# A change to a kernel

A Trainium2 kernel in raw Bass for eight cores. Each change is traced through the code before it is run; then its result is given, and at the end why.

## The inputs

From the reference program:

~~~python
D_MODEL = 1024
BATCH = 8
SEQ = 2048
DEPTH = 1
DEC_BATCH = 16
DEC_SEQ = 32
CHUNK = 64
D_MIX = D_MODEL
D_CONV = D_MIX // 2
CONV_WIDTH = 31
CONV_BUF = CONV_WIDTH - 1
D_HGRN = D_MIX - D_CONV
HGRN_HEADS = 4
HGRN_DK = D_HGRN // HGRN_HEADS
HGRN_DV = D_HGRN // HGRN_HEADS
D_IN = 2 * D_CONV + 4 * D_HGRN
SPLITS = (D_CONV, 2 * D_CONV, 2 * D_CONV + D_HGRN, 2 * D_CONV + 2 * D_HGRN, 2 * D_CONV + 3 * D_HGRN)
N_MEM = 256
MEM_HEADS = 4
MEM_HEAD_DIM = D_MODEL // MEM_HEADS
D_FF = 2816
EPS = 1e-6
def setup_inputs(seed: int = 0) -> dict:
    key = jax.random.key(seed)
    ks = iter(jax.random.split(key, 40))
    def nrm(shape, scale):
        return jax.random.normal(next(ks), shape, jnp.float32) * scale
    def gain(shape):
        return 1.0 + nrm(shape, 0.02)
    return {
        'x_prompt': nrm((BATCH, SEQ, D_MODEL), 1.0),
        'x_sample': nrm((DEC_BATCH, DEC_SEQ, D_MODEL), 1.0),
        'mem_prompt': nrm((BATCH, N_MEM, D_MODEL), 1.0),
        'state_conv': nrm((DEPTH, DEC_BATCH, CONV_BUF, D_CONV), 0.5),
        'state_hgrn': nrm((DEPTH, DEC_BATCH, HGRN_HEADS, HGRN_DK, HGRN_DV), 0.5),
        'cache_mem_k': nrm((DEPTH, DEC_BATCH, N_MEM, MEM_HEADS, MEM_HEAD_DIM), 1.0),
        'cache_mem_v': nrm((DEPTH, DEC_BATCH, N_MEM, MEM_HEADS, MEM_HEAD_DIM), 1.0),
        'ffn1_norm': gain((DEPTH, D_MODEL)),
        'ffn1_w_gate': nrm((DEPTH, D_MODEL, D_FF), D_MODEL ** -0.5),
        'ffn1_w_up': nrm((DEPTH, D_MODEL, D_FF), D_MODEL ** -0.5),
        'ffn1_w_down': nrm((DEPTH, D_FF, D_MODEL), D_FF ** -0.5),
        'mix_norm': gain((DEPTH, D_MODEL)),
        'w_in': nrm((DEPTH, D_MODEL, D_IN), D_MODEL ** -0.5),
        'conv_dw': nrm((DEPTH, CONV_WIDTH, D_CONV), CONV_WIDTH ** -0.5),
        'conv_dw_b': nrm((DEPTH, D_CONV), 0.02),
        'conv_ln_g': gain((DEPTH, D_CONV)),
        'conv_ln_b': nrm((DEPTH, D_CONV), 0.02),
        'hgrn_lb': nrm((DEPTH + 1, D_HGRN), 0.1),
        'hgrn_norm': gain((DEPTH, HGRN_HEADS, HGRN_DV)),
        'w_out': nrm((DEPTH, D_MIX, D_MODEL), D_MIX ** -0.5),
        'mem_norm': gain((DEPTH, D_MODEL)),
        'mem_wk': nrm((DEPTH, D_MODEL, D_MODEL), D_MODEL ** -0.5),
        'mem_wv': nrm((DEPTH, D_MODEL, D_MODEL), D_MODEL ** -0.5),
        'xattn_norm': gain((DEPTH, D_MODEL)),
        'xattn_wq': nrm((DEPTH, D_MODEL, D_MODEL), D_MODEL ** -0.5),
        'xattn_wo': nrm((DEPTH, D_MODEL, D_MODEL), D_MODEL ** -0.5),
        'ffn2_norm': gain((DEPTH, D_MODEL)),
        'ffn2_w_gate': nrm((DEPTH, D_MODEL, D_FF), D_MODEL ** -0.5),
        'ffn2_w_up': nrm((DEPTH, D_MODEL, D_FF), D_MODEL ** -0.5),
        'ffn2_w_down': nrm((DEPTH, D_FF, D_MODEL), D_FF ** -0.5),
        'final_norm': gain((D_MODEL,)),
    }
~~~

## The kernel

This version passes the check below. Parts that the changes do not touch are left out, as marked.

~~~python
import numpy as np
from contextlib import ExitStack
import concourse.bass as bass
import concourse.mybir as mybir
from concourse.bass_utils import run_bass_kernel_spmd
F32 = mybir.dt.float32
BF16 = mybir.dt.bfloat16
AF = mybir.ActivationFunctionType
ALU = mybir.AluOpType
AX = mybir.AxisListType
D = 1024
KC = 8
# ... lines 13 to 16 left out
T = NPR + 2 * NSM
NT = 17
# ... lines 19 to 24 left out
FT = [[0, 1, 2, 3], [4, 5, 6, 7], [8, 9, 10, 11], [12, 13, 14], [15, 16]]
# ... lines 26 to 31 left out
    def wait_ge(self, sem, v):
        if v > self.had.get(sem.name, 0):
            self.had[sem.name] = v
            self.e.wait_ge(sem, v)
def rows_of(t):
    return 128 if t < 16 else 64
def build_nc():
# ... lines 39 to 45 left out
    x_in = din("x_in", [T, D])
# ... lines 47 to 75 left out
    with ExitStack() as st:
# ... lines 77 to 84 left out
        xres = sb("xres", [128, NT, D], F32)
# ... lines 86 to 143 left out
        ustg = [ustg0] + [xres[:, t, :].bitcast(BF16).rearrange("p (c f n) -> p c f n", c=4, f=4) for t in (7, 11)]
# ... lines 145 to 154 left out
        win = [xres[:, 2 * i:2 * i + 2, :].rearrange("p a b -> p (a b)").bitcast(BF16).rearrange("p (k f) -> p k f", k=KC)
               for i in (0, 1, 2, 3)]
        wout = xres[:, 8:12, :].rearrange("p a b -> p (a b)").bitcast(BF16).rearrange("p (c f) -> p c f", c=KC)
        qk0 = xres[:, 12:14, :].rearrange("p a b -> p (a b)").bitcast(BF16)
        qd = [qk0[:, 0:2048].rearrange("p (h n) -> p h n", h=4), at(50176, "qd1", [128, 4, 512], BF16)]
        kd = [qk0[:, 2048:4096].rearrange("p (h n) -> p h n", h=4), at(54272, "kd1", [128, 4, 512], BF16)]
        xr = [xres[:, 14 + i, :] for i in range(3)]
# ... lines 162 to 206 left out
        l_idf = sem("l_idf"); l_xt = [sem(f"l_xt{i}") for i in range(4)]; l_x = [sem(f"l_x{i}") for i in range(5)]; l_gb = sem("l_gb")
        l_wga = sem("l_wga"); l_wua = sem("l_wua")
        l_wg = [sem(f"l_wg{i}") for i in range(2)]
# ... lines 210 to 217 left out
        l_wq = sem("l_wq"); l_wo = sem("l_wo"); l_kv0 = sem("l_kv0"); l_kvs = sem("l_kvs"); l_cvs = sem("l_cvs")
        l_x2 = [sem(f"l_x2{i}") for i in range(4)]
        t_kvo = [sem("t_kvo0"), sem("t_kvo1")]; t_kv = sem("t_kv")
        t_x1 = [sem(f"t_x1{i}") for i in range(5)]; t_xg = [sem("t_xg0"), sem("t_xg1")]
        t_cvo = sem("t_cvo"); t_x2 = sem("t_x2"); t_S = sem("t_S"); t_y = [sem(f"t_y{i}") for i in range(4)]
        s_sq = sem("s_sq"); s_mh = sem("s_mh"); s_ms = sem("s_ms"); s_rs = sem("s_rs")
        s_xn = sem("s_xn"); s_xT = sem("s_xT"); s_xTc = sem("s_xTc"); s_idb = sem("s_idb")
        s_pg = sem("s_pg"); s_pu = sem("s_pu"); s_pd = sem("s_pd"); s_sg = sem("s_sg"); s_h = sem("s_h"); s_xa = sem("s_xa")
        s_kvd = sem("s_kvd"); s_kve = sem("s_kve"); s_toep = sem("s_toep")
        s_cv = sem("s_cv"); s_cg = sem("s_cg"); s_tn = sem("s_tn"); s_cu = sem("s_cu"); s_cue = sem("s_cue")
        s_hz = sem("s_hz"); s_hp = sem("s_hp"); s_hc = sem("s_hc"); s_halo = sem("s_halo")
        s_cvu = sem("s_cvu"); s_acc = sem("s_acc"); s_bs = sem("s_bs"); s_bg = sem("s_bg"); s_lr = sem("s_lr")
        s_yh = sem("s_yh"); s_yT = sem("s_yT"); s_ymc = sem("s_ymc"); s_cop = sem("s_cop"); s_cvo = sem("s_cvo")
        s_lb = sem("s_lb"); s_fc = sem("s_fc"); s_wog = sem("s_wog"); s_SbS = sem("s_SbS")
        s_grp = sem("s_grp"); s_vc = sem("s_vc"); s_gt = sem("s_gt"); s_qs = sem("s_qs")
        s_tf = sem("s_tf"); s_f = sem("s_f"); s_lf = sem("s_lf"); s_gc = sem("s_gc")
        s_eg = sem("s_eg"); s_egn = sem("s_egn"); s_egl = sem("s_egl"); s_qd = sem("s_qd"); s_kd = sem("s_kd")
        s_kT = sem("s_kT"); s_kTc = sem("s_kTc"); s_AT = sem("s_AT"); s_ATm = sem("s_ATm"); s_P = sem("s_P")
        s_U = sem("s_U"); s_S = sem("s_S"); s_Sb = sem("s_Sb"); s_o = sem("s_o"); s_osq = sem("s_osq"); s_rso = sem("s_rso")
        s_yy = sem("s_yy"); s_hT = sem("s_hT"); s_hTc = sem("s_hTc"); s_res = sem("s_res")
        s_qc = sem("s_qc"); s_sc = sem("s_sc"); s_mx = sem("s_mx"); s_nmx = sem("s_nmx")
        s_ex = sem("s_ex"); s_rr = sem("s_rr"); s_Pn = sem("s_Pn"); s_pt = sem("s_pt"); s_PTc = sem("s_PTc")
        s_pv = sem("s_pv"); s_oT = sem("s_oT"); s_ares = sem("s_ares")
        s_y = sem("s_y")
        ITEMS = [(gi, b) for gi in range(len(FG)) for b in range(5)]
        NI = len(ITEMS)
        U = [0]
        DN = [0]
        for gi_, b_ in ITEMS:
            U.append(U[-1] + FG[gi_][1])
            DN.append(DN[-1] + 2 * len(FT[b_]))
        XA = DN[-1]
        UA = U[-1]
        KVS = {7: 0, 8: 1, 9: 2, 10: 3, 12: 4, 13: 5, 14: 6, 15: 7, 16: 8, 17: 9, 19: 10, 20: 11, 22: 12, 23: 13}
        TOEP = {17: [6], 18: [7], 19: [8], 20: [9], 21: [10], 22: [11], 23: [12],
                24: [0, 1], 25: [2, 3], 26: [4, 5], 27: [13, 14], 28: [15]}
        GSEQ = []
        for u_ in range(-7, 17):
            if 0 <= u_ + 3 <= 16:
                GSEQ += [("v", u_ + 3), ("g", u_ + 3)]
            if 0 <= u_ + 7 <= 19:
                GSEQ += [("q", u_ + 7), ("f", u_ + 7)]
            if u_ in (15, 16):
                GSEQ += [("aq", 4 * (u_ - 15) + c_) for c_ in range(4)]
            if 0 <= u_ <= 16:
                GSEQ += [("out", 2 * u_), ("out", 2 * u_ + 1)]
        QPLAN = {0: [(1, 0), (1, 1), (1, 2)], 1: [(1, 3), (1, 4), (1, 5)], 2: [(1, 6), (1, 7)]}
        for a_ in range(3, 15):
            b_ = 2 + (a_ - 3) // 4
            QPLAN[a_] = [(b_, 2 * ((a_ - 3) % 4)), (b_, 2 * ((a_ - 3) % 4) + 1)]
        for a_ in range(-1, 18):
            GSEQ += [("aq", 8 * b_ + c_) for b_, c_ in QPLAN.get(a_, [])]
            if 1 <= a_:
                GSEQ += [("wo", 2 * (a_ - 1)), ("wo", 2 * (a_ - 1) + 1)]
        GPOS = {kg: i for i, kg in enumerate(GSEQ)}
        def made(kind, m):
            return GPOS[(kind, m)] + 1
        ANORM = {-1: [6, 7], 1: [8, 9], 2: [10, 11], 3: [12], 4: [13], 5: [14], 6: [15], 7: [16]}
        def xg_h(i):
            hb = i // 4
            return (xgH[hb % 2], 512) if hb < 4 else (xgS, 64)
        def sp(e):
            w = Waits(e)
            def gain(n, src):
                w.wait_ge(s_xn, n)
                e.dma_start(out=gb[:], in_=src.partition_broadcast(128)).then_inc(l_gb, 16)
            e.dma_start(out=idf[:], in_=ident_d).then_inc(l_idf, 16)
            for t in range(4):
                e.dma_start(out=xres[:, t, :], in_=x_in[t * 128:(t + 1) * 128, :]).then_inc(l_xt[t], 16)
                if t == 0:
# ... lines 288 to 296 stand in the diff
            w.wait_ge(l_wd[1], 16)
            e.dma_start(out=memt[:], in_=mem_in.rearrange("(t p) d -> p t d", p=128)).then_inc(l_mem, 16)
            for tt, dd in ((lb2, lb2_d), (gn, gn_d)):
                e.dma_start(out=tt[:], in_=dd).then_inc(l_sm, 16)
            for tt, dd in ((clg, clg_d), (clb, clb_d)):
                e.dma_start(out=tt[:], in_=dd).then_inc(l_sm, 16)
            gain(NBMEM, n_mem)
            gain(NBMIX, n_mix)
            for s in range(4):
                mt, dh = s // 2, s % 2
                w.wait_ge(s_kve, s + 1)
                e.dma_start(out=mv_out[mt * 128:(mt + 1) * 128, dh * 512:(dh + 1) * 512], in_=kvo[s % 2][:]).then_inc(t_kvo[s % 2], 16)
            e.dma_start(out=v0d, in_=kb[:]).then_inc(t_kv, 16)
            for s in range(4, 8):
                mt, dh = (s - 4) // 2, s % 2
                w.wait_ge(s_kve, s + 1)
                e.dma_start(out=mk_out[mt * 128:(mt + 1) * 128, dh * 512:(dh + 1) * 512], in_=kvo[s % 2][:]).then_inc(t_kvo[s % 2], 16)
            for i in range(3):
                w.wait_ge(s_kve, 10 + 2 * i)
                e.dma_start(out=ktd[i], in_=ktst[:]).then_inc(t_kv, 16)
            for b in range(4):
                n0, n = FB[b]
                w.wait_ge(s_xa, DN[26 + b])
                e.dma_start(out=x1d[n0:n0 + n, :].rearrange("(t p) d -> p t d", p=128),
                            in_=xres[:, FT[b][0]:FT[b][-1] + 1, :]).then_inc(t_x1[b], 16)
            w.wait_ge(s_xa, XA)
            e.dma_start(out=x1d[1920:2048, :], in_=xres[:, 15, :]).then_inc(t_x1[4], 16)
            e.dma_start(out=x1d[2048:2112, :], in_=xres[0:64, 16, :]).then_inc(t_x1[4], 16)
            w.wait_ge(s_pd, XA)
            e.dma_start(out=cbB[:], in_=cb_d.partition_broadcast(128)).then_inc(l_ch, 16)
            w.wait_ge(s_hz, 2)
            for i in range(2):
                e.dma_start(out=hist[i][2:32, :], in_=st_conv[i]).then_inc(l_ch, 16)
            def xg_store(b):
                w.wait_ge(s_xTc, NBMIX + 4 * b + 4)
                e.dma_start(out=xnd[b], in_=xgC[b % 2][:]).then_inc(t_xg[b % 2], 16)
            def xg_load(b):
                w.wait_ge(t_xg[b % 2], 32)
                e.dma_start(out=xgH[b % 2][:], in_=xnd[b]).then_inc(l_xg[b % 2], 16)
            xg_store(0)
            for b in range(4):
                w.wait_ge(s_cu, 4 * b + 4)
                if b >= 2:
                    w.wait_ge(s_cvu, 4 * (b - 1))
                    w.wait_ge(s_halo, b)
                for p in range(4):
                    for cq in range(4):
                        e.dma_start(out=ubuf[b % 2][p * 32:(p + 1) * 32, cq::4, 8:136],
                                    in_=ustg[USTG[b]][cq * 32:(cq + 1) * 32, :, p, :]).then_inc(l_ub[b % 2], 16)
                if b < 3:
                    xg_store(b + 1)
                if b == 2:
                    w.wait_ge(s_toep, 16)
                    e.dma_start(out=tri64[:], in_=tri64_d).then_inc(l_tri, 16)
                    e.dma_start(out=tri32[:], in_=tri32_d).then_inc(l_tri, 16)
                    e.dma_start(out=rstS[:], in_=rst32_d).then_inc(l_rst, 16)
                    w.wait_ge(s_cg, 12)
                    xg_load(0)
                    gain(NBATT, n_xattn)
                    w.wait_ge(t_x1[4], 32)
                    w.wait_ge(t_x1[3], 16)
                    for h in range(3):
                        e.dma_start(out=xr[h], in_=w_out[512 + h * 128:640 + h * 128, :]).then_inc(l_wog[h], 16)
            w.wait_ge(s_cg, 20)
            e.dma_start(out=rstP[:], in_=rst64_d).then_inc(l_rst, 16)
            xg_load(1)
            w.wait_ge(s_cu, 20)
            for p in range(4):
                for cq in range(4):
# ... lines 366 to 369 left out
            def xr_load(t):
                e.dma_start(out=xr[(t + 1) % 3][0:rows_of(t), :],
                            in_=x1d[t * 128:t * 128 + rows_of(t), :]).then_inc(l_xr[(t + 1) % 3], 16)
# ... lines 373 to 382 left out
            def x2_load(b):
                e.dma_start(out=xres[:, 4 * b:4 * b + 4, :],
# ... lines 385 to 415 left out
            e.dma_start(out=xres[:, 12:14, :], in_=x2d[1536:1792, :].rearrange("(t p) d -> p t d", p=128)).then_inc(l_x2[3], 16)
# ... lines 417 to 423 left out
            for t in range(NT):
                w.wait_ge(s_y, t + 1)
                e.dma_start(out=y_out[t * 128:t * 128 + rows_of(t), :], in_=yb[t % 4][0:rows_of(t), :]).then_inc(t_y[t % 4], 16)
# ... lines 427 to 432 left out
        def pool(e):
# ... lines 434 to 440 left out
            def rstds(nb, t0, t1):
                for t in range(t0, t1):
                    rows = rows_of(t)
                    rstd_of_rows(nb + t, t, rows)
# ... lines 445 to 453 left out
            def ffn_first(p, views, part):
                _, wgs, wus, wds = ffn_mem[p][:4]
                wg_v, wu_v, wd_v = views
                if part == 0:
                    e.dma_start(out=wgs[0][:, :, 0:256], in_=wg_v[:, :, 0:256]).then_inc(l_wga, 16)
                    e.dma_start(out=wus[0][:, :, 0:256], in_=wu_v[:, :, 0:256]).then_inc(l_wua, 16)
                elif part == 1:
                    e.dma_start(out=wgs[0][:, :, 256:512], in_=wg_v[:, :, 256:512]).then_inc(l_wg[0], 16)
# ... lines 462 to 464 left out
            def ffn_group(p, views, gi):
# ... lines 466 to 471 left out
                e.dma_start(out=wgs[s][:, :, 0:gf * 128], in_=wg_v[:, :, f0 * 128:(f0 + gf) * 128]).then_inc(l_wg[s], 16)
# ... lines 473 to 482 left out
            w.wait_ge(l_wg[0], 16)
            ffn_first(0, v1, 2)
            rstds(NBF1, 4, 8)
            w.wait_ge(l_x[2], 16)
# ... lines 487 to 531 left out
            w.wait_ge(s_xn, NBMIX + 8)
# ... lines 533 to 538 left out
            w.wait_ge(s_xn, NBMIX + 12)
# ... lines 540 to 560 left out
            def o_root(t):
                rows = rows_of(t)
# ... lines 563 to 584 left out
                if u + 5 <= 19:
                    egl_copy(u + 5)
                if u == 14:
                    rstds(NBATT, 0, 4)
                if u == 16:
                    rstds(NBATT, 4, 8)
            w.wait_ge(s_yy, 17)
            w.wait_ge(s_o, 17)
            for i in range(2):
                e.dma_start(out=Vt[1 + i][:], in_=cv_in[i].rearrange("(t p) d -> p t d", p=128)).then_inc(l_cvs, 16)
            v2 = ffn_views(w2g, w2u, w2d)
            rstds(NBATT, 8, 17)
            w.wait_ge(s_grp, made("aq", 31))
            ffn_first(1, v2, 0)
            ffn_first(1, v2, 1)
            w.wait_ge(t_S, 48)
            w.wait_ge(s_ares, 2)
            ffn_first(1, v2, 2)
            rstds(NBF2, 0, 4)
            w.wait_ge(s_ares, 34)
            ffn_group(1, v2, 1)
            rstds(NBF2, 4, NT)
            for gi in range(2, 6):
                ffn_group(1, v2, gi)
            rstds(NBFIN, 0, NT)
        def pe(e):
            w = Waits(e)
            def norm_T(n, rows=128):
                w.wait_ge(s_idb, 1)
                w.wait_ge(s_xn, n + 1)
                w.wait_ge(s_xTc, n)
                for k in range(KC):
                    mm = e.transpose(out=BF[:, k * 128:k * 128 + rows], in_=xnb[n % 2][0:rows, k * 128:(k + 1) * 128],
                                     identity=idb[0:rows, 0:rows])
                mm.then_inc(s_xT, 1)
            def kv_step(s):
                w.wait_ge(s_xTc, NBMIX)
                w.wait_ge(s_kve, s)
                if s < 8:
                    w.wait_ge(l_wkv, 16 if s < 4 else 32)
                    mt, dh = (s % 4) // 2, s % 2
                    for k in range(KC):
                        mm = e.matmul(B0[:, :], lhsT=mnT[:, k, mt * 128:(mt + 1) * 128], rhs=wkv[:, k, dh * 512:(dh + 1) * 512],
                                      start=(k == 0), stop=(k == KC - 1))
                else:
                    if s >= 10:
                        w.wait_ge(l_ck, 16 * ((s - 10) // 2 + 1))
                    for k in range(KC):
                        mm = e.transpose(out=BF[:, k * 128:(k + 1) * 128], in_=kb[:, s % 2, k * 128:(k + 1) * 128], identity=idb[:])
                mm.then_inc(s_kvd, 1)
            def ffn(p):
                xnT, wgs, wus, wds, sg, hT = ffn_mem[p]
                nb = (NBF1, NBF2)[p]
                def gate_up(i):
                    gi, b = ITEMS[i]
                    gf = FG[gi][1]
                    s = gi % 2
                    n = FB[b][1]
                    nxt = FT[b + 1] if gi == 0 and b < 4 else []
                    k_w = 16 * (3 * p + gi // 2 + 1)
                    w.wait_ge(s_xTc, nb + FT[b][-1] + 1)
                    for fi in range(2 if p == 0 and i == 0 else 0, gf):
                        u = p * UA + U[i] + fi
                        if gi == 0 and fi < 2:
                            w.wait_ge(l_wga, 16 * (p + 1))
                        else:
                            w.wait_ge(l_wg[s], k_w)
                        w.wait_ge(s_sg, u - 1)
                        for k in range(KC):
                            mm = e.matmul(pg[u % 2][:, 0:n], lhsT=wgs[s][:, k, fi * 128:(fi + 1) * 128], rhs=xnT[b][:, k, :],
# ... lines 655 to 661 stand in the diff
                            w.wait_ge(l_wu[s], k_w)
                        w.wait_ge(s_h, u - 1)
                        for k in range(KC):
# ... lines 665 to 671 stand in the diff
                            norm_T(NBMIX + fi)
                def down(i):
                    gi, b = ITEMS[i]
                    gf = FG[gi][1]
                    s = gi % 2
                    d = p * XA + DN[i]
                    w.wait_ge(l_wd[s], 16 * (3 * p + gi // 2 + 1))
                    w.wait_ge(s_h, p * UA + U[i + 1])
                    for ti, t in enumerate(FT[b]):
                        rows = rows_of(t)
                        for dh in range(2):
                            w.wait_ge(s_xa, d - 2)
                            for fi in range(gf):
                                mm = e.matmul(pd[d % 3][0:rows, :], lhsT=hT[i % 2][:, fi, ti * 128:ti * 128 + rows],
                                              rhs=wds[s][:, fi, dh * 512:(dh + 1) * 512], start=(fi == 0), stop=(fi == gf - 1))
                            mm.then_inc(s_pd, 1)
                            d += 1
                def start_up():
                    for h in range(2):
                        c = 256 * h
                        for t in (2 * h, 2 * h + 1):
                            norm_T(NBF1 + t)
                        w.wait_ge(s_xTc, 2 * h + 2)
                        for fi in range(2):
                            w.wait_ge(l_wga, 16)
                            for k in range(KC):
                                mm = e.matmul(pg[fi][:, c:c + 256], lhsT=wgs[0][:, k, fi * 128:(fi + 1) * 128],
                                              rhs=xnT[0][:, k, c:c + 256], start=(k == 0), stop=(k == KC - 1))
                            if h == 1:
                                mm.then_inc(s_pg, 1)
                            w.wait_ge(l_wua, 16)
                            for k in range(KC):
                                mm = e.matmul(pu[fi][:, c:c + 256], lhsT=wus[0][:, k, fi * 128:(fi + 1) * 128],
                                              rhs=xnT[0][:, k, c:c + 256], start=(k == 0), stop=(k == KC - 1))
                            if h == 1:
                                mm.then_inc(s_pu, 1)
                if p == 0:
                    start_up()
                gate_up(0)
                for i in range(NI):
                    if i + 1 < NI:
                        gate_up(i + 1)
                    down(i)
                    if p == 0 and i in (5, 6):
                        norm_T(NBMEM + i - 5)
                    if p == 0 and i in KVS:
                        kv_step(KVS[i])
            def y_T(b, cc):
                w.wait_ge(s_yh, 4 * b + 4)
                w.wait_ge(s_ymc, 4 * b + cc)
                w.wait_ge(s_hc, 2)
                for p in range(4):
                    mm = e.matmul(B7[:, :].rearrange("q (n f) -> q f n", f=4)[:, p, :], lhsT=yh[:, p, cc * 128:(cc + 1) * 128], rhs=idb[:],
                                  start=True, stop=True)
                mm.then_inc(s_yT, 1)
            def y_T_sample():
                w.wait_ge(s_yh, 20)
                w.wait_ge(s_ymc, 16)
                for cc in range(4):
                    for p in range(4):
                        mm = e.matmul(B7[:, cc * 64:(cc + 1) * 64].rearrange("q (s n f) -> q f n s", s=2, f=4)[:, p, :, :],
                                      lhsT=yh[0:16, p, cc * 128:(cc + 1) * 128],
                                      rhs=idb[0:16, 0:16].rearrange("q (n s) -> q n s", s=2), start=True, stop=True)
                mm.then_inc(s_yT, 1)
            def pairs(b, ccs):
                n = MN[b]
                xg = xgC[b % 2] if b < 4 else xgS
                w.wait_ge(s_xTc, NBMIX + min(NT, 4 * b + 4))
                w.wait_ge(l_winc, 32)
                for cc in ccs:
# ... lines 742 to 759 left out
                    if t < NT:
                        norm_T(NBMIX + t, rows_of(t))
# ... lines 762 to 837 left out
            def h_tokens(kind, part, t):
                b = t // 4
                rows = rows_of(t)
# ... lines 841 to 861 left out
            def k_T(t):
                b, lo, rows = t // 4, (t % 4) * 128, rows_of(t)
# ... lines 864 to 869 left out
            def h_scores(t):
                b, lo, rows = t // 4, (t % 4) * 128, rows_of(t)
# ... lines 872 to 887 left out
            def h_o(t):
                b, lo, rows = t // 4, (t % 4) * 128, rows_of(t)
# ... lines 890 to 908 left out
            def h_yT(u, norms):
                rows = rows_of(u)
# ... lines 911 to 917 left out
            def h_out(u, dh):
                rows = rows_of(u)
# ... lines 920 to 941 left out
            def h_slot(u):
# ... lines 943 to 961 left out
                if u == 14:
                    w.wait_ge(s_hTc, 15)
                    norm_T(NBATT)
                    norm_T(NBATT + 1)
# ... lines 966 to 970 left out
                if u == 14:
                    norm_T(NBATT + 2)
                    norm_T(NBATT + 3)
                if u == 16:
                    w.wait_ge(s_hTc, 17)
                    norm_T(NBATT + 4)
                    norm_T(NBATT + 5)
# ... lines 978 to 980 left out
            def scores(a):
                lc, rows, b = (a % 4) * 128, rows_of(a), a // 4
# ... lines 983 to 1003 left out
            def p_T(a, norms):
                rows = rows_of(a)
# ... lines 1006 to 1012 left out
            def p_v(a):
                rows = rows_of(a)
# ... lines 1015 to 1034 left out
            def attn_o(t, dh):
                rows = rows_of(t)
# ... lines 1037 to 1043 left out
            def a_slot(a):
# ... lines 1045 to 1058 left out
                if len(nn) > 0:
                    if 0 <= a <= 16:
                        w.wait_ge(s_PTc, a + 1)
                    norm_T(nn[0], 64 if nn[0] == NBATT + 16 else 128)
# ... lines 1063 to 1068 left out
                if len(nn) > 1:
                    norm_T(nn[1])
# ... lines 1071 to 1077 left out
            pairs(3, range(4))
            y_T(1, 0)
            pairs(4, (0, 1))
            conv_unit(2, 0)
            y_T(1, 1)
            pairs(4, (2, 3))
            y_T(1, 2)
            h_slot(-7)
            y_T(1, 3)
            conv_unit(2, 1)
            conv_unit(2, 2)
            h_slot(-6)
            conv_unit(2, 3)
            h_slot(-5)
            for j in range(4):
                conv_unit(3, j)
                y_T(2, j)
            h_slot(-4)
            conv_unit(4, 0)
            y_T(3, 0)
            conv_unit(4, 1)
            y_T(3, 1)
            conv_unit(4, 2)
            conv_out(0)
            y_T(3, 2)
            conv_unit(4, 3)
            y_T(3, 3)
            h_slot(-3)
            y_T_sample()
            conv_out(1)
            h_slot(-2)
            conv_out(2)
            for u in range(-1, 17):
                h_slot(u)
            for a in range(-1, 18):
                a_slot(a)
            w.wait_ge(s_ares, 34)
            w.wait_ge(s_ex, 68)
            w.wait_ge(s_oT, 34)
            ffn(1)
        def act(e):
            w = Waits(e)
            def square(n, t):
                rows = rows_of(t)
                w.wait_ge(s_sq, n)
                e.activation(out=sqj[0:rows, :], in_=xres[0:rows, t, :], func=AF.Square, scale=1.0 / 32.0,
                             accum_out=ss[0:rows, t:t + 1]).then_inc(s_sq, 1)
            def norm_copy(n, dst, rows=128):
                w.wait_ge(s_xT, n + 1)
                e.copy(out=dst, in_=BF[:, 0:1024].rearrange("p (k t) -> p k t", k=KC)[:, :, 0:rows]).then_inc(s_xTc, 1)
            def xT_slice(xnT, t):
                b = [b for b in range(5) if t in FT[b]][0]
                lo = (t - FT[b][0]) * 128
                return xnT[b][:, :, lo:lo + rows_of(t)]
            def kv_evict(s):
                w.wait_ge(s_kvd, s + 1)
                if s < 8:
                    mt, dh = (s % 4) // 2, s % 2
                    w.wait_ge(t_kvo[s % 2], 16 * (s // 2))
                    if s == 4:
                        w.wait_ge(t_kv, 16)
                    e.copy(out=kvo[s % 2][:], in_=B0[:, :])
                    e.copy(out=kb[:, mt, dh * 512:(dh + 1) * 512], in_=B0[:, :]).then_inc(s_kve, 1)
                else:
                    w.wait_ge(t_kv, 16 + 16 * ((s - 8) // 2))
                    e.copy(out=ktst[:, :, (s % 2) * 128:(s % 2) * 128 + 128],
                           in_=BF[:, 0:1024].rearrange("p (k t) -> p k t", k=KC)).then_inc(s_kve, 1)
            def ffn(p):
                xnT, wgs, wus, wds, sg, hT = ffn_mem[p]
# ... lines 1147 to 1153 stand in the diff
                if p == 0:
                    sq(0)
                    sq(1)
                    cp(0)
                    sq(2)
                    cp(1)
                    sq(3)
                    cp(2)
                    cp(3)
                for i, (gi, b) in enumerate(ITEMS):
                    n = FB[b][1]
                    nxt = FT[b + 1] if gi == 0 and b < 4 else []
                    for fi in range(FG[gi][1]):
                        u = p * UA + U[i] + fi
# ... lines 1168 to 1177 stand in the diff
                            w.wait_ge(s_xa, DN[25] + 2 * fi + 2)
                            square(NBMIX + fi, fi)
                        if p == 0 and i == 28 and fi >= 1:
                            norm_copy(NBMIX + fi - 1, xgC[0][:, :, (fi - 1) * 128:fi * 128])
                        if p == 0 and i == 29 and fi == 0:
                            norm_copy(NBMIX + 3, xgC[0][:, :, 384:512])
                    if p == 0 and i == 4:
                        w.wait_ge(l_mem, 16)
                        for mt in range(2):
                            w.wait_ge(s_sq, NBMEM + mt)
                            e.activation(out=sqj[:], in_=memt[:, mt, :], func=AF.Square, scale=1.0 / 32.0,
                                         accum_out=mss[:, mt:mt + 1]).then_inc(s_sq, 1)
                    if p == 0 and i - 1 in (5, 6):
                        norm_copy(NBMEM + i - 6, mnT[:, :, (i - 6) * 128:(i - 5) * 128])
                    if p == 0 and i - 1 in KVS:
                        kv_evict(KVS[i - 1])
                    if p == 0 and i == 29:
                        w.wait_ge(s_xa, DN[27])
                        for t in range(4, 8):
                            square(NBMIX + t, t)
                    if p == 1 and i > 25:
                        final_squares(i - 1)
                if p == 1:
                    final_squares(NI - 1)
            def final_squares(i):
                for k, t in enumerate(FT[ITEMS[i][1]]):
                    w.wait_ge(s_xa, XA + DN[i] + 2 * k + 2)
                    square(NBFIN + t, t)
            def tanh_gate(b, cc):
                i, n = 4 * b + cc, MN[b]
                w.wait_ge(s_cg, i + 1)
                if i >= 2:
                    w.wait_ge(s_cu, i - 1)
                if i >= 14:
                    w.wait_ge(s_cue, i - 13)
                e.activation(out=tnc[i % 2][:, 0:n], in_=(B3, B4)[i % 2][:, 0:n], func=AF.Tanh, scale=0.5).then_inc(s_tn, 1)
            def mix_copy(t):
                b, lo = t // 4, (t % 4) * 128
                if b < 4:
                    if b >= 2:
                        w.wait_ge(t_xg[b % 2], 16)
                    norm_copy(NBMIX + t, xgC[b % 2][:, :, lo:lo + 128])
                else:
                    norm_copy(NBMIX + t, xgS[:], 64)
            def ymc_out(b, cc):
                w.wait_ge(s_yT, 4 * b + cc + 1)
                w.wait_ge(l_sm, 64)
                e.activation(out=ymc[:, cc, 512 * b:512 * b + 512], in_=B7[:, :], func=AF.Silu,
                             bias=clb[:, cc:cc + 1], scale=clg[:, cc:cc + 1]).then_inc(s_ymc, 1)
            def ymc_sample():
                w.wait_ge(s_yT, 17)
                for cc in range(4):
                    e.activation(out=ymc[:, cc, 2048:2112], in_=B7[:, cc * 64:(cc + 1) * 64], func=AF.Silu,
                                 bias=clb[:, cc:cc + 1], scale=clg[:, cc:cc + 1]).then_inc(s_ymc, 1)
            def conv_slot(b):
                def sq(cc):
                    t = 4 * b + 8 + cc
                    if t < NT:
                        w.wait_ge(s_xa, XA)
                        square(NBMIX + t, t)
                def cp(cc):
                    t = 4 * b + 4 + cc
                    if t < NT:
                        mix_copy(t)
                for cc in range(4):
                    tanh_gate(b, cc)
                    cp(cc)
                    sq(cc)
                if b == 2:
# ... lines 1247 to 1253 left out
            def h_slot(u):
                t = u + 1
                i7, i6, i5 = u + 7, u + 6, u + 5
                if 0 <= t <= 16:
                    rows = rows_of(t)
# ... lines 1259 to 1275 left out
                if 0 <= u + 3 <= 16:
                    v, rows = u + 3, rows_of(u + 3)
# ... lines 1278 to 1315 left out
                if 0 <= t <= 16:
                    rows = rows_of(t)
# ... lines 1318 to 1355 left out
            def exps(a):
                rows = rows_of(a)
# ... lines 1358 to 1365 left out
            def pT_copy(a):
                rows = rows_of(a)
# ... lines 1368 to 1384 left out
                    attn_copy(nn[0])
                if 11 <= a <= 14:
                    norm_copy(NBF2 + a - 11, ffn_mem[1][0][0][:, :, (a - 11) * 128:(a - 10) * 128])
                if len(nn) > 1:
                    attn_copy(nn[1])
                for t in ANORM.get(a + 1, []):
                    if a + 1 >= 0:
                        w.wait_ge(l_x2[t // 4 if t < 14 else 3], 16)
                        w.wait_ge(s_res, 34)
                        square(NBATT + t, t)
                if 10 <= a <= 13:
                    w.wait_ge(s_ares, 2 * (a - 10) + 2)
                    square(NBF2 + a - 10, a - 10)
            ffn(0)
            for b in range(4):
                conv_slot(b)
            w.wait_ge(s_lb, 1)
            e.activation(out=th[:], in_=lbd[:], func=AF.Tanh, scale=0.5).then_inc(s_lb, 1)
            ymc_out(1, 0)
            tanh_gate(4, 0)
            tanh_gate(4, 1)
            ymc_out(1, 1)
            tanh_gate(4, 2)
            tanh_gate(4, 3)
            ymc_out(1, 2)
            h_slot(-7)
            ymc_out(1, 3)
            h_slot(-6)
            h_slot(-5)
            for cc in range(4):
                ymc_out(2, cc)
            h_slot(-4)
            ymc_out(3, 0)
            ymc_out(3, 1)
            cvo_copy(0)
            ymc_out(3, 2)
            ymc_out(3, 3)
            h_slot(-3)
            ymc_sample()
            cvo_copy(1)
            h_slot(-2)
            cvo_copy(2)
            for u in range(-1, 17):
                h_slot(u)
            for a in range(-1, 18):
                a_slot(a)
            ffn(1)
        def dve(e):
            w = Waits(e)
            def norm_scale(n, t, gains):
                rows = rows_of(t)
                w.wait_ge(s_rs, n + 1)
                w.wait_ge(l_gb, 16 * gains)
                w.wait_ge(s_xT, n - 1)
                e.scalar_tensor_tensor(out=xnb[n % 2][0:rows, :], in0=xres[0:rows, t, :], scalar=rstd[0:rows, t:t + 1], in1=gb[0:rows, :],
                                       op0=ALU.mult, op1=ALU.mult).then_inc(s_xn, 1)
            def toep_build(cb):
                w.wait_ge(l_wl, 32)
                w.wait_ge(s_kvd, 8)
                if not 6 <= cb <= 12:
                    w.wait_ge(s_kvd, 14)
                    w.wait_ge(t_kv, 64)
                    w.wait_ge(t_kvo[0], 64)
                    w.wait_ge(t_kvo[1], 64)
                e.tensor_tensor(out=toep[:, cb, :, :], in0=wl[:, cb, :].unsqueeze(2).to_broadcast([128, 34, 32]),
                                in1=sel[:, :].unsqueeze(1).to_broadcast([128, 34, 32]), op=ALU.mult).then_inc(s_toep, 1)
            def ffn(p):
                xnT, wgs, wus, wds, sg, hT = ffn_mem[p]
                nb = (NBF1, NBF2)[p]
# ... lines 1454 to 1460 stand in the diff
                        scale(t)
                def hidden(i):
                    gi, b = ITEMS[i]
                    n = FB[b][1]
                    nxt = FT[b + 1] if gi == 0 and b < 4 else []
                    for fi in range(FG[gi][1]):
                        u = p * UA + U[i] + fi
                        w.wait_ge(s_sg, u + 1)
                        w.wait_ge(s_pu, u + 1)
# ... lines 1470 to 1476 stand in the diff
                            norm_scale(NBMIX + fi - 2, fi - 2, 3)
                        if p == 0 and i == 28 and fi < 2:
                            norm_scale(NBMIX + fi + 2, fi + 2, 3)
                        if p == 1 and i >= 27:
                            final_scale(i - 2, fi)
                    if p == 0 and i in (5, 6):
                        mt = i - 5
                        n = NBMEM + mt
                        w.wait_ge(s_rs, n + 1)
                        w.wait_ge(l_gb, 32)
                        w.wait_ge(s_xT, n - 1)
                        e.scalar_tensor_tensor(out=xnb[n % 2][:], in0=memt[:, mt, :], scalar=mrs[:, mt:mt + 1], in1=gb[:],
                                               op0=ALU.mult, op1=ALU.mult).then_inc(s_xn, 1)
                def final_scale(i, k):
                    tl = FT[ITEMS[i][1]]
                    if k < len(tl):
                        t = tl[k]
                        rows = rows_of(t)
                        w.wait_ge(l_gb, 16 * 6)
                        w.wait_ge(s_rs, NBFIN + t + 1)
                        if t >= 4:
                            w.wait_ge(t_y[t % 4], 16 * (t // 4))
                        e.scalar_tensor_tensor(out=yb[t % 4][0:rows, :], in0=xres[0:rows, t, :], scalar=rstd[0:rows, t:t + 1], in1=gb[0:rows, :],
                                               op0=ALU.mult, op1=ALU.mult).then_inc(s_y, 1)
                def residual(i):
                    gi, b = ITEMS[i]
                    d = p * XA + DN[i]
                    for t in FT[b]:
                        rows = rows_of(t)
                        for dh in range(2):
                            w.wait_ge(s_pd, d + 1)
                            if gi >= 1:
                                w.wait_ge(s_xa, d - 33)
                            e.scalar_tensor_tensor(out=xres[0:rows, t, dh * 512:(dh + 1) * 512], in0=pd[d % 3][0:rows, :], scalar=0.5,
                                                   in1=xres[0:rows, t, dh * 512:(dh + 1) * 512], op0=ALU.mult, op1=ALU.add).then_inc(s_xa, 1)
                            d += 1
                hidden(0)
                for i in range(NI):
                    if i + 1 < NI:
                        hidden(i + 1)
                    residual(i)
                    if p == 0:
                        for cb in TOEP.get(i, []):
                            toep_build(cb)
                if p == 1:
                    for i in (NI - 2, NI - 1):
                        for k in range(4):
                            final_scale(i, k)
            def mix_scale(t):
                if t < NT:
                    w.wait_ge(s_xa, XA)
                    norm_scale(NBMIX + t, t, 3)
            def glu(b, cc):
                i = 4 * b + cc
                bank = (B1, B2)[i % 2]
                tn = tnc[i % 2]
                w.wait_ge(s_cv, i + 1)
                w.wait_ge(s_tn, i + 1)
                if b < 4:
                    if b == 1:
                        w.wait_ge(t_x1[1], 16)
                        w.wait_ge(s_xn, NBMIX + 8)
                    if b == 2:
                        w.wait_ge(l_ub[0], 256)
                    if b == 3:
                        w.wait_ge(t_x1[2], 16)
                        w.wait_ge(s_xn, NBMIX + 12)
                    if b == 3:
                        e.scalar_tensor_tensor(out=uext[:, cc, :], in0=tn[:, 482:512], scalar=1.0, in1=bank[:, 482:512],
# ... lines 1546 to 1619 left out
            def h_res(u, dh):
                rows = rows_of(u)
# ... lines 1622 to 1626 left out
            def h_mask(t):
                rows = rows_of(t)
# ... lines 1629 to 1635 left out
            def h_y(u):
                rows = rows_of(u)
# ... lines 1638 to 1664 left out
            def h_yTc(u):
                rows = rows_of(u)
# ... lines 1667 to 1734 left out
            def maxima(a):
                rows = rows_of(a)
# ... lines 1737 to 1748 left out
            def normalize(a):
                rows = rows_of(a)
# ... lines 1751 to 1759 left out
            def o_copy(a, hb):
                rows = rows_of(a)
# ... lines 1762 to 1766 left out
            def attn_res(t, dh):
                rows = rows_of(t)
                bank = GBANK[GPOS[("wo", 2 * t + dh)] % 3]
                w.wait_ge(s_grp, made("wo", 2 * t + dh))
                e.tensor_tensor(out=xres[0:rows, t, dh * 512:(dh + 1) * 512], in0=bank[0:rows, :],
                                in1=xres[0:rows, t, dh * 512:(dh + 1) * 512], op=ALU.add).then_inc(s_ares, 1)
# ... lines 1773 to 1868 left out
def make_in_maps(inp):
# ... lines 1870 to 1885 left out
    for b in range(N_CORES):
        m = dict(shared)
        m["x_in"] = np.ascontiguousarray(np.concatenate(
# ... lines 1889 to 1912 left out
~~~

## The check

Each version is built for the chip and then run in the instruction-level simulator with its race detector on. The run must end, and the outputs must be finite and agree with the reference within bounds. A version can fail by a data race, a semaphore race, a deadlock, NaN or inf, wrong values, a read of memory that it has not written, or a refusal by the build. The simulator fills memory that was never written with NaN and refuses most reads of bytes that still belong to an earlier tile.

## Change 1, to the kernel above

~~~diff
--- before.py
+++ after.py
@@ -288,9 +288,13 @@
                     gain(0, n_ffn1)
             for g in range(1, 4):
                 if g == 1:
-                    w.wait_ge(l_wua, 16)
-                else:
-                    w.wait_ge(l_x[g - 1], 16)
+                    w.wait_ge(l_wg[0], 16)
+                    for t in range(4):
+                        e.dma_start(out=xres[:, 4 + t, :], in_=x_in[512 + t * 128:640 + t * 128, :]).then_inc(l_xt[t], 16)
+                    continue
+                w.wait_ge(l_xt[3], 32)
+                if g == 3:
+                    w.wait_ge(l_x[2], 16)
                 e.dma_start(out=xres[:, 4 * g:4 * g + 4, :],
                             in_=x_in[g * 512:(g + 1) * 512, :].rearrange("(t p) d -> p t d", p=128)).then_inc(l_x[g], 16)
             e.dma_start(out=xres[0:64, 16, :], in_=x_in[2048:2112, :]).then_inc(l_x[4], 16)
@@ -655,7 +659,8 @@
                                           start=(k == 0), stop=(k == KC - 1))
                         mm.then_inc(s_pg, 1)
                         if fi == 3 and len(nxt) >= 3:
-                            norm_T(nb + nxt[2], rows_of(nxt[2]))
+                            j = 1 if p == 0 and i == 0 else 2
+                            norm_T(nb + nxt[j], rows_of(nxt[j]))
                         if gi == 0 and fi < 2:
                             w.wait_ge(l_wua, 16 * (p + 1))
                         else:
@@ -665,7 +670,7 @@
                             mm = e.matmul(pu[u % 2][:, 0:n], lhsT=wus[s][:, k, fi * 128:(fi + 1) * 128], rhs=xnT[b][:, k, :],
                                           start=(k == 0), stop=(k == KC - 1))
                         mm.then_inc(s_pu, 1)
-                        for j in ((), (0,), (1,), (3,))[fi] if p == 1 or i > 0 else ((), (), (0, 1), (3,))[fi]:
+                        for j in ((), (0,), (1,), (3,))[fi] if p == 1 or i > 0 else ((), (), (0,), (2, 3))[fi]:
                             if j < len(nxt):
                                 norm_T(nb + nxt[j], rows_of(nxt[j]))
                         if p == 0 and i == 28:
@@ -1147,7 +1152,7 @@
                 nb = (NBF1, NBF2)[p]
                 def sq(t):
                     if p == 0:
-                        w.wait_ge(l_xt[t] if t < 4 else l_x[t // 4], 16)
+                        w.wait_ge(l_xt[t % 4] if t < 8 else l_x[t // 4], 32 if 4 <= t < 8 else 16)
                     square(nb + t, t)
                 def cp(t):
                     norm_copy(nb + t, xT_slice(xnT, t), rows_of(t))
@@ -1168,10 +1173,10 @@
                         w.wait_ge(s_pg, u + 1)
                         w.wait_ge(s_h, u - 1)
                         e.activation(out=sg[u % 2][:, 0:n], in_=pg[u % 2][:, 0:n], func=AF.Silu).then_inc(s_sg, 1)
-                        for j in ((0, 1), (2, 3), (), ())[fi]:
+                        for j in ((0, 1), (2, 3), (), ())[fi] if p == 1 or i > 0 else ((), (0, 1), (2, 3), ())[fi]:
                             if j < len(nxt):
                                 sq(nxt[j])
-                        for j in ((), (0,), (1,), (2, 3))[fi]:
+                        for j in ((), (0,), (1,), (2, 3))[fi] if p == 1 or i > 0 else ((), (), (0,), (1, 2, 3))[fi]:
                             if j < len(nxt):
                                 cp(nxt[j])
                         if p == 0 and i == 27:
@@ -1454,7 +1459,7 @@
                 gains = (1, 5)[p]
                 def scale(t):
                     if p == 0:
-                        w.wait_ge(l_xt[t] if t < 4 else l_x[t // 4], 16)
+                        w.wait_ge(l_xt[t % 4] if t < 8 else l_x[t // 4], 32 if 4 <= t < 8 else 16)
                     norm_scale(nb + t, t, gains)
                 if p == 0:
                     for t in range(4):
@@ -1470,7 +1475,7 @@
                         if i >= 2:
                             w.wait_ge(s_pd, p * XA + DN[i - 1])
                         e.tensor_tensor(out=hT[i % 2][:, fi, 0:n], in0=sg[u % 2][:, 0:n], in1=pu[u % 2][:, 0:n], op=ALU.mult).then_inc(s_h, 1)
-                        for j in ((0, 1), (2,), (3,), ())[fi]:
+                        for j in ((0, 1), (2,), (3,), ())[fi] if p == 1 or i > 0 else ((), (0, 1), (2,), (3,))[fi]:
                             if j < len(nxt):
                                 scale(nxt[j])
                         if p == 0 and i == 27 and fi >= 2:
~~~

### Trace

1. The hunks in order.
 - `sp`, g=1: the gate becomes `l_wg[0]` ≥ 16. Rows 512–1023 go tile by tile into `xres[:, 4..7, :]`, each incrementing `l_xt[0..3]` a second time (to 32). `l_x[1]` is no longer incremented. g=2 waits `l_xt[3]` ≥ 32, and g=3 also waits `l_x[2]` ≥ 16.
 - `pe`, `gate_up`, fi=3 between `pg` and `pu`: for p=0, i=0 the transpose is nxt[1] instead of nxt[2].
 - `pe`, after `pu`: item 0 of p=0 has nxt[0] at fi=2 and nxt[2], nxt[3] at fi=3.
 - `act`, `sq`: tiles 4–7 wait `l_xt[t % 4]` ≥ 32.
 - `act`, item 0: squares move to fi=1 and fi=2, and copies to fi=2 (0) and fi=3 (1, 2, 3).
 - `dve`, `scale`: the same wait change.
 - `dve`, item 0: scales are (0,1) at fi=1, (2) at fi=2 and (3) at fi=3.

2. Addresses and shapes of the new loads. t=0 gives `xres[:, 4, :]` from rows 512:640, and t=3 gives `xres[:, 7, :]` from 896:1024. Each is 128×1024 F32 on both sides. Together they cover exactly what g=1 loaded before, so no byte of tiles 4–7 is left unwritten. `continue` skips the old combined load, so nothing is written twice.

3. Who still needs `l_x[1]`? `sq` and `scale` now choose `l_xt` for t < 8, so `l_x[t // 4]` starts at index 2. `sp` g=2 uses `l_xt[3]`, and g=3 uses `l_x[2]`. The pool line `w.wait_ge(l_x[2], 16)` names index 2. No printed line waits on index 1. Pool lines 473–482 and 487–531 are left out and are not guessed at.

4. Can the `sp` gate stall? `l_wg[0]` gets 16 from `ffn_first(0, v1, 1)`, and the pool itself waits for it before `ffn_first(0, v1, 2)` and `rstds(NBF1, 4, 8)`. So the producer precedes any need for tiles 4–7 on the printed lines. `sp` issues the first four x tiles and `gain(0, n_ffn1)` before the gate. That gain's wait is `s_xn` ≥ 0, which `Waits` drops, so the first tiles do not hang on the gate.

5. Order of numbering in item 0. FT[1] = 4,5,6,7. PE transposes 4 (after fi=2 `pu`), 5 (inside fi=3), then 6 and 7 (after fi=3 `pu`). ACT squares 4,5 then 6,7, and copies 4 then 5,6,7. DVE scales 4,5, then 6, then 7. All ascend without gaps, matching `s_sq`, `s_xn`, `s_xT` and `s_xTc` as counters. The conditional expression applies after the `[fi]` index, so other items keep the old lists; in those the fi=3 middle transpose is still j=2.

6. Does some engine wait in a circle, early part? After start-up `s_xT` = 4 and `s_pg` = `s_pu` = 2. ACT does Silu 0, then Silu 1, sq(4), sq(5). DVE writes h(0), h(1), then scale(4) (`s_rs` ≥ 5, `s_xT` ≥ 3) and scale(5) (`s_rs` ≥ 6, `s_xT` ≥ 4). The pool's rstds need only the squares. PE at fi=2 needs `s_sg` ≥ 1 and `s_h` ≥ 1, both met. norm_T(4) needs `s_xn` ≥ 5 and `s_xTc` ≥ 4, both reachable.

7. Later part. ACT Silu 2 needs `s_pg` ≥ 3 and `s_h` ≥ 1, then does sq(6), sq(7), then cp(4) with `s_xT` ≥ 5 from norm_T(4). DVE h(2) needs `s_pu` ≥ 3, which precedes norm_T(4). Then scale(6) needs `s_xT` ≥ 5. PE at fi=3 does `pg`, then norm_T(5) with `s_xn` ≥ 6 and `s_xTc` ≥ 5 (cp(4)), then `pu` with `s_h` ≥ 2. Silu 3 needs `s_h` ≥ 2 and `s_pg` ≥ 4. cp(5) needs norm_T(5).

8. Last trips. h(3) needs `s_sg` ≥ 4 and `s_pu` ≥ 4, then scale(7) needs `s_xT` ≥ 6, given by norm_T(5). norm_T(6) needs `s_xn` ≥ 7 and `s_xTc` ≥ 6; norm_T(7) needs `s_xn` ≥ 8 and `s_xTc` ≥ 7 from cp(6). Then cp(7) brings `s_xTc` to 8, which gate_up(1) awaits. Every wait points to an earlier event, so the cycle does not exist.

9. Are `xnb`, `BF` and `xnT[1]` still protected? scale(6) reuses `xnb[0]` after `s_xT` ≥ 5, meaning norm_T(4) read it. norm_T(5) reuses `BF` after `s_xTc` ≥ 5. gate_up(1) reads `xnT[1]` only after all four copies. ACT and DVE each wait for 32 on their own tile's semaphore before reading `xres`, and the later residual of tiles 4–7 on DVE follows those waits.

10. Could a wait of 16 on `l_xt[t]` be met by the second load? The Trainium skill's DMA page says that two DMAs in flight sharing a semaphore can fill a count between them, and that completion is not FIFO per issuing engine. So the first load must have been seen complete before the second is issued. `sp` does not wait `l_xt[t]` ≥ 16; it waits `l_wg[0]` ≥ 16. That orders the loads only if the pool issues part 1 after something depending on tiles 0–3, for example the rstd work that follows ACT's squares, each behind `l_xt[t]` ≥ 16.

11. The deciding pool lines are left out. Part 0 and part 1 are separate calls, and part 1 must come before the printed `l_wg[0]` wait. The rstds for tiles 0–3 are needed by start-up and must come before the printed `rstds(NBF1, 4, 8)`. Their order relative to part 1 is not shown, so this stays open. The waits of 32 themselves need both loads in full, so they are sound.

12. g=2 now starts after tile 7's load alone. It fills tiles 8–11, disjoint from 4–6, and increments `l_x[2]`, so nothing overlaps.

13. Weighing. Deadlock, buffer reuse and coverage close by counts. The riskiest access is the second increment of `l_xt[t]`, closed if part 1 of the weights follows the first tiles' statistics behind the `l_wg[0]` gate. No printed line shows a failure. The forecast is a pass, with a semaphore race on `l_xt` as the main alternative.

Verdict before the run: it passes the check (chance of passing: 66 in 100).

### Result

The version failed with a semaphore race.

~~~text
SemaphoreRace: SP (I-16927) increments semaphore 104:l_xt3 from 16 to 32 and is not ordered after DVE (I-12971)'s wait for it >= 16, which can be met by SP (I-16922) (incremented it to 16) and also by this update: on hardware the wait may pass after either.
~~~

## Trying a fix

Step 10 found it: SP I-16927 is tile 7's load, taking `l_xt3` from 16 to 32, and DVE I-12971 is `scale(3)`'s wait. The repair must order each second load after the first 16; waiting in `sp` on `l_xt[t]` covers all four semaphores and both readers.

~~~diff
--- before.py
+++ after.py
@@ -291,4 +291,5 @@
                     w.wait_ge(l_wg[0], 16)
                     for t in range(4):
+                        w.wait_ge(l_xt[t], 16)
                         e.dma_start(out=xres[:, 4 + t, :], in_=x_in[512 + t * 128:640 + t * 128, :]).then_inc(l_xt[t], 16)
                     continue
~~~

Each second increment now follows the increments that the waits for 16 in `act` and `dve` count, so it is safe even if those waits come later. The added wait needs only the queue's own first load, already issued, so it adds no deadlock. The later wait for 32 on `l_xt[3]` is still emitted. A fault hidden behind this one, perhaps in left-out pool lines, is the remaining risk. Chance of passing: 90 in 100.

The patched version passed the check.

The run confirms that one wait per tile on `l_xt[t]` ends the report; the patched version was not run on a chip. The patch cures the fault, since the second load is issued only after the first has landed. It gives up only `sp`'s freedom to issue those four loads, and the ones queued behind them, before the first tiles land. Ordering each second load after the first 16 is not the only repair: ordering it after both readers' waits for 16 would also satisfy the rule, and new semaphores for tiles 4 to 7 would remove the second count.

## Why change 1 failed

The rule is settled from the tools' source: an increment that a wait did not count is safe when it is ordered after the wait, or after the increments that the wait counted. By the report, the gate on `l_wg[0]` gave neither for `l_xt3`. Before the change each `l_xt[t]` was incremented once and tiles 4 to 7 had `l_x[1]`, so no second count existed.

The patched version supplies the second kind of order. DVE may still come late to its wait, but the first load's 16 is by then complete, and a pass at 32 reads the same bytes.

Chip harm in the failing version is unclear (not run). The Trainium skill's DMA page warns that two DMAs in flight on one semaphore can fill a count between them. Whether the first load had in practice always landed by then depends on pool lines left out.

The trace in hindsight. Step 10 asked the right question: "the first load must have been seen complete before the second is issued". One observer is enough for that. Had part 1 of the weights followed ACT's square of tile 3, the second increment would have been ordered after the first load's 16, and DVE's own wait would have been safe too.

The report shows that this order did not exist for tile 3. Likely the pool issues part 1 without waiting for that tile's statistics; its lines are left out. For tiles 0 to 2 the message decides nothing.

Step 11 rightly left the matter open. Step 13 then leaned on the unproven condition, "closed if part 1 of the weights follows the first tiles' statistics", and forecast a pass, though it named `l_xt` as the main alternative. An order that no printed line supplies deserved more weight against the change. The numbering in step 5 and the waits in steps 6 to 8 hold.

To carry over. When a DMA semaphore is incremented a second time, make the issuer of the second increment first see the first count complete, by its own wait or a signal that depends on one; otherwise find, for every engine that waits for the first value, a later signal of that engine which the issuer awaits.
